# A change to a kernel

A Trainium2 kernel in Tile. Each change is traced through the code before it is run; then its result is given, and at the end why.

## The inputs

From the reference program:

~~~python
D_MODEL = 1024
BATCH = 1
SEQ = 512
DEPTH = 1
MEM_LEN = 256
HG_HEADS = 4
HG_KEY_DIM = 128
HG_VAL_DIM = 128
HG_KW = HG_HEADS * HG_KEY_DIM
HG_VW = HG_HEADS * HG_VAL_DIM
HG_CHUNK = 64
ATT_Q_HEADS = 8
ATT_KV_HEADS = 2
ATT_GROUP = ATT_Q_HEADS // ATT_KV_HEADS
ATT_HEAD_DIM = 64
ATT_QW = ATT_Q_HEADS * ATT_HEAD_DIM
ATT_KVW = ATT_KV_HEADS * ATT_HEAD_DIM
WINDOW = 128
ATT_BLOCK = 128
ROPE_THETA = 500000.0
ROT_DIM = ATT_HEAD_DIM // 4
MEM_HEADS = 4
MEM_HEAD_DIM = D_MODEL // MEM_HEADS
D_FF = 2816
CONV_WIDTH = 3
NORM_EPS = 1e-6
IN_SPLITS = (HG_KW, HG_KW, HG_KW, HG_VW, HG_VW, ATT_QW, ATT_KVW, ATT_KVW, D_MODEL, D_MODEL)
IN_COLS = sum(IN_SPLITS)
SPLIT_IDX = [int(c) for c in np.cumsum(IN_SPLITS)[:-1]]
DEPTH_2 = 2
N_EVEN = (DEPTH_2 + 1) // 2
N_ODD = DEPTH_2 // 2
POOL_WINDOWS = (2, 4, 8, 16)
POOL_GROUPS = len(POOL_WINDOWS)
POOL_DIM = D_MODEL // 2
POOL_GROUP_DIM = POOL_DIM // POOL_GROUPS
MLA_HEADS = 8
QK_NOPE_DIM = D_MODEL // 16
Q_BLOCK = 128
def setup_inputs(seed=0):
    out = dict(first_inputs(seed))
    for name, value in second_inputs(seed + 1).items():
        if name != "x":
            out[name + "_2"] = value
    return out
def setup_inputs(seed=0):
    import zlib
    import numpy as np
    out = dict(_drawn_inputs(seed))
    spreads = {}
    factors = {'norm_mix': 3.517,
     'hg_norm': 5.359,
     'attn_sink': 64.0,
     'norm_mem': 8.0,
     'norm_mem_kv': 8.0,
     'norm_ffn': 2.682,
     'conv_b': 7.71,
     'a_q_a_norm_2': 8.0,
     'a_kv_a_norm_2': 5.766,
     'a_q_head_norm_2': 8.0,
     'a_k_head_norm_2': 8.0,
     'ffn2_norm_2': 7.688,
     'a_pool_scale_2': 7.448}
    for name, (base, spread) in spreads.items():
        noise = np.random.default_rng([zlib.crc32(name.encode()), seed]).standard_normal(out[name].shape)
        drawn = base * np.exp(spread * noise) if base else spread * noise
        out[name] = __import__('jax').numpy.asarray(drawn.astype(out[name].dtype))
    for name, factor in factors.items():
        out[name] = (out[name] * factor).astype(out[name].dtype)
    return out
~~~

## The kernel

This version passes the check below. Parts that the changes do not touch are left out, as marked.

~~~python
from contextlib import ExitStack
import numpy as np
import concourse.bass as bass
import concourse.tile as tile
from concourse import mybir
from concourse._compat import with_exitstack
F32 = mybir.dt.float32
F32R = mybir.dt.float32r
U8 = mybir.dt.uint8
I32 = mybir.dt.int32
AF = mybir.ActivationFunctionType
ALU = mybir.AluOpType
AX = mybir.AxisListType
S = 512
D = 1024
M = 256
NF = 22
HF = NF // 2
EPS = 1e-6
BIG = 3.0e38
TINY = 2.0 ** -60
LEVELS = (32, 16, 8, 4, 2, 1)
PCOLS = {}
# ... lines 24 to 33 left out
NPAR = _n
CCOLS = {}
# ... lines 36 to 39 left out
NCST = _n
NMSK = 32 * 5
def ts(i, n=128):
    return slice(i * n, (i + 1) * n)
@with_exitstack
def two_blocks(ctx: ExitStack, tc: tile.TileContext, a: dict, out: bass.AP, upto=99):
    nc = tc.nc
    one = ctx.enter_context(tc.tile_pool(name="one", bufs=1))
    wp = ctx.enter_context(tc.tile_pool(name="wp", bufs=3))
    tp = ctx.enter_context(tc.tile_pool(name="tp", bufs=3))
    phase = [one]
    def slot(tag, shape=(128, 512), dt=F32, pool=None):
        return (pool or one).tile(list(shape), dt, tag=tag, name=tag)
    def mslot(i):
        return phase[0].tile([128, 520], F32, tag=f"s{i}", name=f"s{i}")
    def tmp(n=512, dt=F32):
        return tp.tile([128, 520], dt, tag="tmp", name="tmp")[:, :n]
    def ctmp(n=512):
        return phase[0].tile([128, 512], F32, tag="ctmp", name="ctmp", bufs=3)[:, :n]
    pcount = [0]
    banks = [None, 0]
    def set_banks(**bufs):
        if banks[0] is not None:
            banks[0].__exit__(None, None, None)
        banks[0] = tc.tile_pool(name="pp", bufs=1, space=bass.MemoryType.PSUM, reuse_waits="tile")
        banks[1] = banks[0].__enter__()
        banks.append(bufs)
    ctx.callback(lambda: banks[0].__exit__(None, None, None))
    def bank(tag):
        bufs = banks[-1]
        tag = tag if tag in bufs else "pc" if "pc" in bufs else "pg"
        return banks[1].tile([128, 512], F32, tag=tag, name=tag, bufs=bufs[tag])
    def psum():
        return bank("pg")
    def cpsum():
        return bank("pc")
    def npsum():
        return bank("pn")
    def opsum():
        return bank("po")
    par = one.tile([128, NPAR], F32, name="par")
    cst = one.tile([128, NCST], F32, name="cst")
    msk = one.tile([128, NMSK], U8, name="msk")
    nc.sync.dma_start(par, a["par"])
    x = [one.tile([128, 512], F32, name=f"x{c}") for c in range(8)]
    def P(name, i, n=1):
        o = PCOLS[name] + i
        return par[:, o:o + n]
    def C(name, n, i=0):
        o = CCOLS[name] + i
        return cst[:, o:o + n]
# ... lines 91 to 93 left out
    def weights(src, n, view=None):
        extra[1] += 1
        if extra[0] is not None and extra[1] % 5 >= 3:
            pool, sfx, bufs = extra[0], "x", 2
        else:
            pool, sfx, bufs = wp, "", 3
        wr = pool.tile([128, 1024], F32, tag="wr" + sfx, name="wr", bufs=bufs + (sfx == ""))
        wh = pool.tile([128, 1024], F32R, tag="wh" + sfx, name="wh", bufs=bufs)
        wl = pool.tile([128, 1024], F32R, tag="wl" + sfx, name="wl", bufs=bufs)
        nc.sync.dma_start(wr[:, :n] if view is None else view(wr[:, :n]), src)
        nc.scalar.copy(wh[:, :n], wr[:, :n])
        nc.vector.tensor_tensor(wl[:, :n], wr[:, :n], wh[:, :n].bitcast(F32), ALU.subtract)
        return wh, wl
    def mm3(ps, lh, ll, rh, rl, first, last):
        nc.tensor.matmul(ps, lh, rh, start=first, stop=False)
        nc.tensor.matmul(ps, lh, rl, start=False, stop=False)
        nc.tensor.matmul(ps, ll, rh, start=False, stop=last)
    def split(src, ht, lt):
        nc.scalar.copy(ht, src)
        nc.vector.tensor_tensor(lt, src, ht.bitcast(F32), ALU.subtract)
    def split_g(src, g, ht, lt):
        nc.scalar.activation(ht, src, AF.Copy, scale=g)
        nc.vector.scalar_tensor_tensor(lt, src, g, ht.bitcast(F32), ALU.mult, ALU.subtract)
    def unit(w, n, kc, cols=128):
        return weights(w[n], kc * cols, lambda t: t.rearrange("p (k m) -> p k m", k=kc))
    def project(w, n, kc, ah, al, ps=None, cols=128, w0=None):
        wh, wl = unit(w, n, kc, cols) if w0 is None else w0
        ps = psum() if ps is None else ps
        for k in range(kc):
            mm3(ps, wh[:, ts(k, cols)], wl[:, ts(k, cols)], ah[k], al[k], k == 0, k == kc - 1)
        return ps
    def project2(w, n, kc, ah, al):
        wh, wl = weights(w[n:n + 2].rearrange("n p k m -> p n k m"), 2 * kc * 128,
                         lambda t: t.rearrange("p (n k m) -> p n k m", n=2, k=kc))
        res = []
        for j in range(2):
            ps = psum()
            for k in range(kc):
                o = ts(j * kc + k)
                mm3(ps, wh[:, o], wl[:, o], ah[k], al[k], k == 0, k == kc - 1)
            res.append(ps)
        return res
    class Acc:
        def __init__(self, tag):
            self.t = (phase[0] if tag == "acc2" else one).tile([128, 512], F32, tag=tag, name=tag, bufs=1)
            self.n = 0
        def add(self, src, scale=1.0, last=False, n=512, eng=None):
            if self.n == 0:
                nc.scalar.activation(self.t[:, :n], src, AF.Square, scale=scale)
            else:
                q = tmp(n)
                nc.scalar.activation(q, src, AF.Square, scale=scale)
                (nc.vector if last else eng or nc.gpsimd).tensor_tensor(self.t[:, :n], self.t[:, :n], q, ALU.add)
            self.n += 1
    def keep(n=4):
        keep.i = (keep.i + 1) % 8
        return one.tile([128, 8], F32, tag=f"kp{keep.i}", name="kp")[:, :n]
    keep.i = 0
    def small(n=8):
        return tp.tile([128, 16], F32, tag="sm", name="sm", bufs=12)[:, :n]
    mhalf = one.tile([128, 8], F32, name="mhalf")
    nc.vector.memset(mhalf, -0.5)
    def colsum(src, nt=4, rows=128, ps=None, o=0):
        r = rows if isinstance(rows, slice) else slice(0, rows)
        ps = npsum() if ps is None else ps
        for i in range(nt):
            nc.tensor.matmul(ps[:, o + i:o + i + 1], src[r, ts(i)], ones[r, 0:1], start=True, stop=True)
        return ps
    def rsqrt(ms, n):
        r = keep(n)
        nc.gpsimd.tensor_tensor(r, ms, mhalf[:, :n], ALU.pow)
        return r
    def rstd(src, width, nt=4, rows=128):
        ps = colsum(src, nt, rows)
        ms = small(nt)
        nc.vector.tensor_scalar(ms, ps[:, :nt], 1.0 / width, EPS, ALU.mult, ALU.add)
        return rsqrt(ms, nt)
    def spread_ps(col, nt=4):
        ps = npsum()
        for i in range(nt):
            nc.tensor.matmul(ps[:, ts(i)], col[:, i:i + 1].to_broadcast([128, 128]), ident, start=True, stop=True)
        return ps
    def spread(col, nt=4, tag="rb"):
        ps = spread_ps(col, nt)
        pool, bufs = (one, 2) if tag == "rb" else (phase[0], 1)
        rb = pool.tile([128, 512], F32, tag=tag, name=tag, bufs=bufs)[:, :nt * 128]
        nc.scalar.copy(rb, ps[:, :nt * 128])
        return rb
    xh = [None] * 8
    xl = [None] * 8
    def xtiles(c):
        xh[c] = slot(f"xh{c}", dt=F32R)
        xl[c] = slot(f"xl{c}", dt=F32R)
    class Prep:
        def __init__(self, gain, i0=0):
            self.gain, self.i0 = gain, i0
            self.acc = Acc("acc")
        def operand(self, c):
            xtiles(c)
            split_g(x[c], P(self.gain, self.i0 + c), xh[c], xl[c])
        def __call__(self, c):
            self.operand(c)
            self.acc.add(x[c], last=c == 7)
        def finish_col(self):
            self.col = rstd(self.acc.t, D)
        def finish_row(self):
            self.rb = spread(self.col)
    def hslot(i):
        return slot(f"hh{i}", dt=F32R), slot(f"hl{i}", dt=F32R)
    def residual(ps, c, rb=None, f=1.0):
        if rb is None:
            nc.vector.tensor_tensor(x[c], x[c], ps, ALU.add)
        else:
            t = tmp()
            nc.vector.scalar_tensor_tensor(t, ps, f, rb, ALU.mult, ALU.mult)
            nc.vector.tensor_tensor(x[c], x[c], t, ALU.add)
    def ffn(prep, gate, up, goff, uoff, wd, factor, nxt, conv=False):
        for half in range(2):
            hh, hl = [], []
            for j in range(HF):
                n = half * HF + j
                pg = project(gate, goff + n, 8, xh, xl)
                if n == 0:
                    prep.finish_col()
                pu = project(up, uoff + n, 8, xh, xl)
                if n == 0:
                    prep.finish_row()
                rb = prep.rb
                if conv:
                    g = tmp(514)
                    nc.gpsimd.memset(g[:, 0:1], 0.0)
                    nc.gpsimd.memset(g[:, 513:514], 0.0)
                    nc.vector.tensor_tensor(g[:, 1:513], pg, rb, ALU.mult)
                    y = ctmp()
                    nc.scalar.activation(y, g[:, 0:512], AF.Identity, scale=P("conv_w", n), bias=P("conv_b", n))
                    for k in (1, 2):
                        nc.vector.scalar_tensor_tensor(
                            y, g[:, k:k + 512], P("conv_w", 22 * k + n), y, ALU.mult, ALU.add)
                else:
                    y = ctmp()
                    nc.vector.tensor_tensor(y, pg, rb, ALU.mult)
                nc.scalar.activation(y, y, AF.Silu)
                nc.vector.tensor_tensor(y, y, pu, ALU.mult)
                h, l = hslot((half * HF + j) % 12)
                split(y, h, l)
                hh.append(h)
                hl.append(l)
            for c in range(8):
                ps = psum()
                for k0, k1 in ((0, 6), (6, HF)):
# ... lines 244 to 246 left out
                    for k in range(k0, k1):
                        mm3(ps, wh[:, ts(k - k0)], wl[:, ts(k - k0)], hh[k], hl[k], k == 0, k == HF - 1)
                residual(ps, c, prep.rb, factor)
                if half == 1:
                    nxt(c)
    def dump():
        for c in range(8):
            nc.sync.dma_start(out[ts(c)], x[c])
    def steps(gen, n):
        for _ in range(n):
            if next(gen, gen) is gen:
                return
    mixers = tc.tile_pool(name="mix", bufs=1)
    phase[0] = mixers.__enter__()
    set_banks(pg=3, pc=4, po=1)
    QR, FZF, FZB, GR, QA, KA, VA, GTR, GTA = 0, 4, 8, 12, 16, 20, 21, 22, 30
    win = a["w_in"]
# ... lines 264 to 270 left out
    nc.sync.dma_start(cst, a["cst"])
    posi = slot("hh0", dt=I32)
    nc.sync.dma_start(posi, bass.AP(a["positions"].tensor, 0, [[0, 128], [1, 512]]))
    nc.scalar.copy(small(8), mhalf)
    prep = Prep("norm_mix")
    for c in range(8):
        prep.operand(c)
    for c in range(8):
        prep.acc.add(x[c], eng=nc.vector)
    ps_ka = project(win, KA, 8, xh, xl, w0=w_ka)
    prep.finish_col()
    ps_va = project(win, VA, 8, xh, xl, w0=w_va)
    prep.finish_row()
    rb, rcol = prep.rb, prep.col
    cos, sin = slot("hl6"), slot("hl7")
    ang, kq, ta = ctmp(), ctmp(), ctmp()
    nc.vector.tensor_copy(ang, posi)
# ... lines 288 to 300 left out
    lbt = one.tile([128, 32], F32, name="lbt")
# ... lines 302 to 315 left out
    tinyc = one.tile([128, 1], F32, name="tinyc")
    nc.vector.memset(tinyc, TINY)
    nsink = one.tile([128, 8], F32, name="nsink")
    nc.vector.tensor_scalar(nsink, P("attn_sink", 0, 8), -1.0, None, ALU.mult)
    scan = phase[0].tile([128, 520], F32, name="scan")
    nc.gpsimd.memset(scan, 1.0)
    nc.gpsimd.memset(scan.rearrange("p (c i) -> p c i", i=65)[:, :, 0:1], 0.0)
    SWAP = [(i + 8) % 16 if i < 16 else i for i in range(32)]
    def rotated(ps, dst):
        t, u = tmp(), tmp()
        nc.vector.tensor_tensor(t, ps, rb, ALU.mult)
        nc.vector.stream_shuffle(u, t, SWAP)
        nc.gpsimd.tensor_tensor(t, t, cos, ALU.mult)
        nc.vector.tensor_tensor(u, u, sin, ALU.mult)
        nc.vector.tensor_tensor(dst, t, u, ALU.add)
    ka, va = slot("hl4"), slot("hl5")
    rotated(ps_ka, ka)
    vt = tmp()
    nc.vector.tensor_tensor(vt, ps_va, rb, ALU.mult)
    ps = opsum()
    for i in range(4):
        nc.tensor.transpose(ps[:, ts(i)], vt[:, ts(i)], ident)
    nc.scalar.copy(va, ps)
    qa = []
    for c in range(4):
        q = slot(f"hl{c}")
        rotated(project(win, QA + c, 8, xh, xl), q)
        qa.append(q)
    mskf = ctmp(NMSK)
    nc.sync.dma_start(mskf, a["msk"])
    nc.vector.tensor_copy(msk, mskf)
    def gla_proj(h):
        b = h % 2
        q = mslot(b)[:, :512]
        t, u = tmp(), tmp()
        nc.vector.tensor_tensor(t, project(win, QR + h, 8, xh, xl), rb, ALU.mult)
        nc.scalar.activation(u, t, AF.Tanh, scale=0.5)
        nc.vector.scalar_tensor_tensor(q, u, 1.0, t, ALU.add, ALU.mult)
        nc.vector.tensor_scalar(q, q, float(0.5 * 128 ** -0.5), None, ALU.mult)
        res = [q]
        yield
        for d, z in ((0, FZF), (1, FZB)):
            t = tmp()
            nc.vector.tensor_tensor(t, project(win, z + h, 8, xh, xl), rb, ALU.mult)
            nc.scalar.activation(t, t, AF.Tanh, scale=0.5)
            i = 4 * d + h
            nc.vector.tensor_scalar(t, t, fa[:, i:i + 1], fb[:, i:i + 1], ALU.mult, ALU.add)
            k = mslot(2 + 2 * d + b)[:, :512]
            nc.vector.tensor_scalar(k, t, -1.0, 1.0, ALU.mult, ALU.add)
            cc = mslot(6 + 2 * d + b)
            cv = cc.rearrange("p (c i) -> p c i", i=65)
            nc.gpsimd.memset(cv[:, :, 0:1], 0.0)
            nc.scalar.activation(cv[:, :, 1:65], t.rearrange("p (c i) -> p c i", i=64), AF.Ln, bias=tinyc)
            nc.vector.tensor_tensor_scan(cc, scan, cc, 0.0, ALU.mult, ALU.add)
            res += [k, cv]
            if d == 1:
                heads[h] = res
            yield
    heads = {}
    def gx():
        return phase[0].tile([128, 512], F32, tag="gx", name="gx", bufs=4)
    def gla_core(h):
        q, kf, cf, kb, cb = heads[h]
        incf, incb = cf[:, :, 1:65], cb[:, :, 0:64]
        s4 = phase[0].tile([128, 2560], F32, tag="big", name="big")
        sd = s4.rearrange("p (a b) -> p a b", b=640)[:, :, 0:128]
        sb = phase[0].tile([128, 128], F32, tag="sb", name="sb", bufs=2)
        sb3 = sb.rearrange("p (a b) -> p a b", b=32)
        def blocks(lt, rt):
            ps = cpsum()
            for i in range(4):
                for j in range(4):
                    o = ts(4 * i + j, 32)
                    nc.tensor.matmul(ps[ts(j, 32), ts(i, 32)], lt[:, o], rt[:, o], start=True, stop=True)
            return ps[:, 0:128]
        ks = ctmp()
        nc.gpsimd.tensor_tensor(ks, kf, kb, ALU.add)
        nc.scalar.copy(sb, blocks(q, ks))
        yield
        for li, m in enumerate(LEVELS):
            nb = 32 // m
            sh = [128, 8, nb, m]
            ka_, qa_ = gx(), gx()
            half = lambda t, s: t.rearrange("p (c b t j) -> p c b t j", c=8, t=2, j=m)[:, :, :, s, :]
            flat = lambda t, s: t.rearrange("p (b t j) -> p b t j", t=2, j=m)[:, :, s, :]
            inner = lambda t, s: t.rearrange("p c (b t j) -> p c b t j", t=2, j=m)[:, :, :, s, :]
            bdf, bdb = [c[:, :, 0:64].rearrange("p c (b j) -> p c b j", j=2 * m)[:, :, :, m:m + 1].to_broadcast(sh)
                        for c in (cf, cb)]
            nc.gpsimd.tensor_tensor(half(ka_, 0), bdf, inner(incf, 0), ALU.subtract)
            nc.gpsimd.tensor_tensor(half(qa_, 1), inner(incf, 1), bdf, ALU.subtract)
            nc.gpsimd.tensor_tensor(half(ka_, 1), inner(incb, 1), bdb, ALU.subtract)
            nc.gpsimd.tensor_tensor(half(qa_, 0), bdb, inner(incb, 0), ALU.subtract)
            nc.scalar.activation(ka_, ka_, AF.Exp)
            nc.scalar.activation(qa_, qa_, AF.Exp)
            nc.vector.tensor_tensor(flat(ka_, 0), flat(ka_, 0), flat(kf, 0), ALU.mult)
            nc.vector.tensor_tensor(flat(ka_, 1), flat(ka_, 1), flat(kb, 1), ALU.mult)
            nc.vector.tensor_tensor(qa_, qa_, q, ALU.mult)
            if m == 32:
                ps = cpsum()
                for i in range(4):
                    for g in range(4):
                        r, cl = ts(4 * i + g, 32), ts(4 * i + (g ^ 1), 32)
                        nc.tensor.matmul(ps[ts(g, 32), ts(i, 32)], ka_[:, r], qa_[:, cl], start=True, stop=True)
                for g in range(4):
                    nc.scalar.copy(sd[ts(g, 32), :, ts(g ^ 1, 32)],
                                   ps[ts(g, 32), 0:128].rearrange("p (a b) -> p a b", b=32))
            else:
# ... lines 423 to 428 left out
        for d, k, cv, inc in ((0, kf, cf, incf), (1, kb, cb, incb)):
            ex = phase[0].tile([128, 16], F32, tag="ex", name="ex", bufs=2)
# ... lines 431 to 440 left out
            nc.scalar.activation(ex, ex, AF.Exp)
            ea, eb = gx(), gx()
            nc.scalar.activation(v3(ea), inc, AF.Exp)
            nc.gpsimd.tensor_tensor(v3(eb), cv[:, :, 64:65].to_broadcast([128, 8, 64]), inc, ALU.subtract)
# ... lines 445 to 451 left out
        ps = cpsum()
        for i in range(4):
            for d in range(2):
                kc, qc = side[d]
                r, cl = (0, 64) if d == 0 else (64, 0)
                nc.tensor.matmul(ps[r:r + 64, ts(i, 64)], kc[:, i * 128 + r:i * 128 + r + 64],
                                 qc[:, i * 128 + cl:i * 128 + cl + 64], start=True, stop=True)
        for r, cl in ((0, 64), (64, 0)):
            nc.scalar.copy(sd[r:r + 64, :, cl:cl + 64], ps[r:r + 64, 0:256].rearrange("p (a b) -> p a b", b=64))
        yield
        for w, eo in ((128, 0), (256, 8)):
# ... lines 463 to 468 left out
            for d in range(2):
# ... lines 470 to 478 left out
                if w == 128:
                    for bb in range(2):
                        ko, qo = (2 * bb, 2 * bb + 1) if d == 0 else (2 * bb + 1, 2 * bb)
                        nc.tensor.matmul(pss[0][:, ts(2 * bb + d)], xx[:, ts(ko)], xx[:, ts(qo)],
                                         start=True, stop=True)
                else:
                    ps = cpsum()
                    ko, qo = (0, 1) if d == 0 else (1, 0)
                    for r in range(2):
                        nc.tensor.matmul(ps[:, ts(r, 256)], xx[:, ts(2 * ko + r)], xx[:, ts(qo, 256)],
                                         start=True, stop=True)
                    o = 2 * ko * 512 + qo * 256
                    nc.scalar.copy(bass.AP(s4.tensor, s4.offset + o, [s4.ap[0], [512, 2], [1, 256]]),
                                   ps.rearrange("p (a b) -> p a b", b=256))
            if w == 128:
                nc.scalar.copy(bass.AP(s4.tensor, s4.offset + 128, [s4.ap[0], [1280, 2], [384, 2], [1, 128]]),
                               pss[0].rearrange("p (a d b) -> p a d b", a=2, d=2))
            yield
        for j in range(4):
            nc.scalar.copy(sd[ts(j, 32), :, ts(j, 32)], sb[ts(j, 32)].rearrange("p (a b) -> p a b", b=32))
        po = cpsum()
        for i in range(4):
            nc.tensor.matmul(po, vr[i][:, ts(h)], s4[:, ts(i, 512)], start=i == 0, stop=i == 3)
        sq = ctmp()
        nc.scalar.activation(sq, po, AF.Square)
        nc.vector.scalar_tensor_tensor(gs[h], po, P("hg_norm", h), gs[h], ALU.mult, ALU.mult)
        rc = rstd(sq, 128)
        yield
# ... lines 507 to 509 left out
    def softmax_tail(p, offs, den, extra=None):
        rd = small(4)
        if extra is not None:
            nc.vector.tensor_tensor(den, den, extra, ALU.add)
        nc.vector.reciprocal(rd, den)
        for i in range(4):
            o0, o1 = offs[i], offs[i + 1]
            nc.vector.tensor_scalar(p[:, o0:o1], p[:, o0:o1], rd[:, i:i + 1], None, ALU.mult)
    def ptile():
        return phase[0].tile([128, 1280], F32, tag="p", name="p", bufs=2)
    def hcols(n=4):
        return [phase[0].tile([128, 4], F32, tag="hc", name="hc", bufs=8) for _ in range(n)]
    woffs = (0, 256, 640, 1024, 1280)
    def window():
        for c in range(4):
            pts = []
            for half in range(2):
                hd = c + 4 * half
# ... lines 528 to 530 left out
                for i in range(4):
                    lo, hi = max(0, i - 1), min(4, i + 2)
                    n = (hi - lo) * 128
                    sc = cpsum()
                    nc.tensor.matmul(sc[:, :n], qa[c][rows, ts(i)], ka[rows, lo * 128:hi * 128],
                                     start=True, stop=True)
                    if i in (1, 2):
                        sv = sc[:, :512].rearrange("p (a b) -> p a b", b=256)[:, :, 0:128]
                        mv = C("wm", 256).rearrange("p (a b) -> p a b", b=128)
                    else:
                        sv = sc[:, 128:256] if i == 0 else sc[:, 0:128]
                        mv = C("wm", 128, 128) if i == 0 else C("wm", 128)
                    nc.vector.tensor_tensor(sv, sv, mv, ALU.min)
                    nc.vector.tensor_reduce(mx[:, i:i + 1], sc[:, :n], AX.X, ALU.max)
                    nc.vector.tensor_scalar(nm[:, i:i + 1], mx[:, i:i + 1], -0.125, nsink[:, hd:hd + 1],
                                            ALU.mult, ALU.min)
                    nc.scalar.activation(p[:, woffs[i]:woffs[i] + n], sc[:, :n], AF.Exp, bias=nm[:, i:i + 1],
                                         scale=0.125, accum_out=den[:, i:i + 1])
                    yield
                nc.scalar.activation(es, nm, AF.Exp, bias=P("attn_sink", hd))
                softmax_tail(p, woffs, den, es)
                pts.append(p)
            po = opsum()
            for i in range(4):
                lo, hi = max(0, i - 1), min(4, i + 2)
                n = (hi - lo) * 128
                pbs = []
                for p in pts:
                    pt = cpsum()
                    for j in range(hi - lo):
                        nc.tensor.transpose(pt[:, ts(j)], p[:, woffs[i] + j * 128:woffs[i] + j * 128 + 128], ident)
                    pb = ctmp()
                    nc.scalar.copy(pb[:, :n], pt[:, :n])
                    pbs.append(pb)
                yield
                for j in range(hi - lo):
                    for half in range(2):
                        o = (lo + j) * 128 + 64 * half
                        nc.tensor.matmul(po[ts(half, 64), ts(i)], va[:, o:o + 64], pbs[half][:, ts(j)],
                                         start=j == 0, stop=j == hi - lo - 1)
            t = slot(f"hh{8 + c}")
            nc.scalar.copy(t, po)
            oa.append(t)
            yield
    oa, sgr, sga, gs = [], [], [], []
    def gate(c, base, dst, tag):
        t = slot(tag)
        nc.vector.tensor_tensor(t, project(win, base + c, 8, xh, xl), rb, ALU.mult)
        nc.scalar.activation(t, t, AF.Tanh, scale=0.5)
        dst.append(t)
    def swish2(c):
        t, u = slot(f"hl{8 + c}"), tmp()
        nc.vector.tensor_tensor(t, project(win, GR + c, 8, xh, xl), rb, ALU.mult)
        nc.scalar.activation(u, t, AF.Tanh, scale=0.5)
        nc.vector.scalar_tensor_tensor(t, u, 1.0, t, ALU.add, ALU.mult)
        gs.append(t)
    wgen = window()
    vps = [psum(), psum(), psum(), opsum()]
    for k2 in range(4):
        wh, wl = weights(a["w_in_v"][0][:, 2 * k2:2 * k2 + 2], 1024, lambda t: t.rearrange("p (k m) -> p k m", m=512))
        for kk in range(2):
            k = 2 * k2 + kk
            for i in range(4):
                nc.tensor.matmul(vps[i], xh[k][:, ts(i)], wh[:, ts(kk, 512)], start=k == 0, stop=False)
                nc.tensor.matmul(vps[i], xl[k][:, ts(i)], wh[:, ts(kk, 512)], start=False, stop=False)
                nc.tensor.matmul(vps[i], xh[k][:, ts(i)], wl[:, ts(kk, 512)], start=False, stop=k == 7)
    vr = []
    for i in range(4):
        v = mslot(10 + i)[:, :512]
        nc.scalar.activation(v, vps[i], AF.Copy, scale=rcol[:, i:i + 1])
        vr.append(v)
    pg = gla_proj(0)
# ... lines 603 to 605 left out
    def fillers():
        for h in range(4):
# ... lines 608 to 614 left out
            if h < 2:
                for c in range(4):
                    gate(4 * h + c, GTR, sgr, f"hh{4 * h + c}")
                    yield
        for c in range(8):
            gate(c, GTA, sga, f"hl{c}")
            yield
    def cores():
        for h in range(4):
            yield from gla_core(h)
# ... lines 625 to 634 left out
    for c, t in enumerate(oa):
        h, l = slot(f"xh{c}", dt=F32R), slot(f"xl{c}", dt=F32R)
        split(t, h, l)
        yh.append(h)
        yl.append(l)
    for c in range(0, 8, 2):
        for j, ps in enumerate(project2(a["w_br_att"], c, 4, yh[:4], yl[:4])):
            nc.vector.scalar_tensor_tensor(sga[c + j], sga[c + j], 1.0, ps, ALU.add, ALU.mult)
    for c, t in enumerate(gs):
        h, l = slot(f"xh{4 + c}", dt=F32R), slot(f"xl{4 + c}", dt=F32R)
        split(t, h, l)
        yh.append(h)
        yl.append(l)
    kmh, kml = [], []
    macc = Acc("acc2")
    for c2 in range(4):
        t = mslot(c2)[:, :512]
        nc.sync.dma_start(t.rearrange("p (k m) -> p k m", k=2),
                          a["mem"][c2 * 256:(c2 + 1) * 256].rearrange("(k p) m -> p k m", p=128))
        h, l = hslot(8 + c2)
        for j in range(2):
            c = 2 * c2 + j
            o = ts(j, 256)
            split_g(t[:, o], P("norm_mem_kv", c), h[:, o], l[:, o])
            macc.add(t[:, o], n=256, last=c == 7)
            kmh.append(h[:, o])
            kml.append(l[:, o])
    mh, ml = [], []
    for c in range(0, 8, 2):
        for j, ps in enumerate(project2(a["w_br_rec"], c, 4, yh[4:], yl[4:])):
            t = sgr[c + j]
            nc.vector.scalar_tensor_tensor(t, t, 1.0, ps, ALU.add, ALU.mult)
            nc.gpsimd.tensor_tensor(t, t, sga[c + j], ALU.add)
            u = tmp()
            nc.scalar.activation(u, t, AF.Copy, scale=0.5)
            h, l = hslot(c + j)
            split(u, h, l)
            mh.append(h)
            ml.append(l)
    prep = Prep("norm_mem")
    for c in range(8):
        if c == 0:
            kcol = rstd(macc.t, D, nt=2)
        if c == 2:
            krb = spread(kcol, nt=2, tag="rb2")
        residual(project(a["w_mix_out"], c, 8, mh, ml), c)
        prep(c)
    if upto == 1:
        dump()
        mixers.__exit__(None, None, None)
        return
    km = []
    for c in range(8):
        if c % 2 == 0:
            kt = mslot(4 + c // 2)[:, :512]
        ps = psum()
        project(a["w_mem_k"], c, 8, kmh, kml, ps=ps[:, :256])
        nc.vector.tensor_tensor(kt[:, ts(c % 2, 256)], ps[:, :256], krb, ALU.mult)
        km.append(kt[:, ts(c % 2, 256)])
    vm = [[None, None], [None, None]]
    def mem_values(nn):
        vps = [psum() for _ in range(2)]
        for k2 in range(4):
            wh, wl = weights(a["w_mem_v"][nn][:, 2 * k2:2 * k2 + 2], 1024,
                             lambda t: t.rearrange("p (k m) -> p k m", m=512))
            for kk in range(2):
                k = 2 * k2 + kk
                for i in range(2):
                    nc.tensor.matmul(vps[i], kmh[k][:, ts(i)], wh[:, ts(kk, 512)], start=k == 0, stop=False)
                    nc.tensor.matmul(vps[i], kml[k][:, ts(i)], wh[:, ts(kk, 512)], start=False, stop=False)
                    nc.tensor.matmul(vps[i], kmh[k][:, ts(i)], wl[:, ts(kk, 512)], start=False, stop=k == 7)
            if k2 < 3:
                yield
        for i in range(2):
            v = mslot(8 + 2 * nn + i)[:, :512]
            nc.scalar.activation(v, vps[i], AF.Copy, scale=kcol[:, i:i + 1])
            vm[nn][i] = v
        yield
    moffs = (0, 256, 512, 768, 1024)
    oh, ol, qm = [], [], []
    def mem_q(c):
        q = mslot(c % 4)[:, :512]
        nc.vector.tensor_tensor(q, project(a["w_mem_q"], c, 8, xh, xl), prep.rb, ALU.mult)
        qm.append(q)
    def mem_head(hd):
        p = ptile()
        nm, den = hcols(2)
        for i in range(4):
            sc = cpsum()
            for j in range(2):
                nc.tensor.matmul(sc[:, :256], qm[2 * hd + j][:, ts(i)], km[2 * hd + j], start=j == 0, stop=j == 1)
            nc.vector.tensor_reduce(nm[:, i:i + 1], sc[:, :256], AX.X, ALU.max)
            nc.vector.tensor_scalar(nm[:, i:i + 1], nm[:, i:i + 1], -0.0625, None, ALU.mult)
            nc.scalar.activation(p[:, ts(i, 256)], sc[:, :256], AF.Exp, bias=nm[:, i:i + 1], scale=0.0625,
                                 accum_out=den[:, i:i + 1])
            if i % 2:
                yield
        softmax_tail(p, moffs, den)
        yield
        pts = []
        for mt in range(2):
            pt = cpsum()
            for i in range(4):
                nc.tensor.transpose(pt[:, ts(i)], p[:, i * 256 + mt * 128:i * 256 + mt * 128 + 128], ident)
            pb = gx()
            nc.scalar.copy(pb, pt)
            pts.append(pb)
            yield
        for j in range(2):
            col = hd * 256 + j * 128
            po = cpsum()
            for mt in range(2):
                nc.tensor.matmul(po, vm[col // 512][mt][:, col % 512:col % 512 + 128], pts[mt],
                                 start=mt == 0, stop=mt == 1)
            h, l = hslot(2 * hd + j)
            split(po, h, l)
            oh.append(h)
            ol.append(l)
            yield
    prep.finish_col()
    steps(mem_values(0), 99)
    prep.finish_row()
    mem_q(0)
    mem_q(1)
    def fillers():
        for c in range(2, 5):
            mem_q(c)
            yield
        g = mem_values(1)
        for _ in range(2):
            steps(g, 2)
            yield
        for c in range(5, 8):
            mem_q(c)
            yield
    fill = fillers()
    for hd in range(4):
        g = mem_head(hd)
        while True:
            if next(g, g) is g:
                break
            if next(g, g) is g:
                break
            steps(fill, 1)
    prep = Prep("norm_ffn")
    for c in range(8):
        residual(project(a["w_mem_o"], c, 8, oh, ol), c)
        prep(c)
    if upto == 2:
        dump()
    mixers.__exit__(None, None, None)
    if upto == 2:
        return
    class Prep2(Prep):
        def __init__(self):
            self.acc = Acc("acc")
            self.acc2 = Acc("acc2")
            self.gg = one.tile([128, 8], F32, name="gg")
            nc.vector.tensor_tensor(self.gg, P("final_norm", 0, 8), P("ffn1_norm_2", 0, 8), ALU.mult)
        def __call__(self, c):
            xtiles(c)
            split_g(x[c], self.gg[:, c:c + 1], xh[c], xl[c])
            self.acc.add(x[c], last=c == 7)
            self.acc2.add(x[c], scale=P("final_norm", c), last=c == 7)
        def finish_col(self):
            self.r1 = r1 = rstd(self.acc.t, D)
            ps = colsum(self.acc2.t)
            ms = small(4)
            nc.vector.tensor_tensor(ms, r1, r1, ALU.mult)
            nc.vector.tensor_tensor(ms, ms, ps[:, :4], ALU.mult)
            nc.vector.tensor_scalar(ms, ms, 1.0 / D, EPS, ALU.mult, ALU.add)
            self.col = keep(4)
            nc.vector.tensor_tensor(self.col, r1, rsqrt(ms, 4), ALU.mult)
        def finish_row(self):
            self.rb = spread(self.col)
            rb1 = spread(self.r1, tag="rb2")
            for c in range(8):
                nc.vector.scalar_tensor_tensor(x[c], x[c], P("final_norm", c), rb1, ALU.mult, ALU.mult)
    def network():
        pool = tc.tile_pool(name="net", bufs=1, reuse_waits="tile")
        phase[0] = extra[0] = pool.__enter__()
        set_banks(pg=7, pn=1)
        return pool
    def network_end(pool):
        pool.__exit__(None, None, None)
        extra[0] = None
# ... lines 821 to 823 left out
    prep = nxt
# ... lines 825 to 831 left out
    prep = nxt
# ... lines 833 to 837 left out
    mixers = tc.tile_pool(name="mix2", bufs=1, reuse_waits="tile")
    phase[0] = mixers.__enter__()
    set_banks(pg=2, pc=4, pn=1, po=1)
    zw = a["a_w_in_2"]
    tq, tk, tk2 = mslot(0)[:, :512], mslot(1)[:, :512], mslot(2)[:, :512]
    nc.sync.dma_start(tq, a["rot_q"])
    nc.sync.dma_start(tk[64:128], a["rot_k"][:, 0:512])
    nc.sync.dma_start(tk2[64:128], a["rot_k"][:, 512:1024])
    def latent(n0, nch, gname, tags, accname):
        hs, ls = [], []
        acc = Acc(accname)
        for c in range(nch):
            ps = project(zw, n0 + c, 8, xh, xl)
            h = slot(tags[2 * c], dt=F32R, pool=None if tags[2 * c][0] == "h" else phase[0])
            l = slot(tags[2 * c + 1], dt=F32R, pool=None if tags[2 * c][0] == "h" else phase[0])
            split_g(ps, P(gname, c), h, l)
            acc.add(ps, last=True)
            hs.append(h)
            ls.append(l)
        return hs, ls, acc
    def lat_col(acc, width):
        ps = colsum(acc.t)
        ms = small(4)
        nc.vector.tensor_tensor(ms, r1sq, ps[:, :4], ALU.mult)
        nc.vector.tensor_scalar(ms, ms, 1.0 / width, EPS, ALU.mult, ALU.add)
        c = keep(4)
        nc.vector.tensor_tensor(c, r1, rsqrt(ms, 4), ALU.mult)
        return c
    kvh, kvl, kvacc = latent(7, 2, "a_kv_a_norm_2", ("hh8", "hl8", "hh9", "hl9"), "acc2")
    prep.finish_col()
    r1 = prep.col
    r1sq = keep(4)
    nc.vector.tensor_tensor(r1sq, r1, r1, ALU.mult)
    qh_, ql_, qacc = latent(4, 3, "a_q_a_norm_2", ("hh10", "hl10", "hh11", "hl11", "lh", "ll"), "hh7")
    prep.finish_row()
    kvcol = lat_col(kvacc, 256)
    kps = project(a["a_w_rope_2"], 0, 8, xh, xl)
    kvb = spread(kvcol, tag="rb2")
    kr0, ksq, kr = mslot(3)[:, :512], mslot(4)[:, :512], mslot(5)[:, :512]
    up = slice(64, 128)
    nc.vector.tensor_tensor(kr0[up], kps[up], prep.rb[up], ALU.mult)
    nc.scalar.activation(ksq[up], kr0[up], AF.Square)
    nc.vector.tensor_scalar(kr0[up], kr0[up], P("kh", 0)[up], None, ALU.mult)
    nc.vector.stream_shuffle(kr[up], kr0[up], [(i + 16) % 32 for i in range(32)])
    nc.vector.tensor_tensor(kr0[up], kr0[up], tk[up], ALU.mult)
# ... lines 883 to 889 left out
    wh, wl = weights(a["a_w_kv_v_2"][0], 1024, lambda t: t.rearrange("p (k m) -> p k m", m=512))
    vv = []
    for i in range(4):
        ps = psum()
        for k in range(2):
            mm3(ps, kvh[k][:, ts(i)], kvl[k][:, ts(i)], wh[:, ts(k, 512)], wl[:, ts(k, 512)], k == 0, k == 1)
        v = mslot(6 + i)[:, :512]
        nc.scalar.activation(v, ps, AF.Copy, scale=kvcol[:, i:i + 1])
        vv.append(v)
    pool_in = {}
    def pooled(g):
        w = 2 << g
        ps = project(zw, g, 8, xh, xl)
        u = mslot(10)
        nc.gpsimd.memset(u[:, 0:8], 0.0)
        nc.vector.tensor_tensor(u[:, 8:520], ps, prep.rb, ALU.mult)
        s0 = u
        step = 1
        while step < w:
            s1 = tmp(520)
            if step < 8:
                nc.gpsimd.memset(s1[:, 0:8], 0.0)
# ... lines 912 to 919 left out
        h, l = hslot(g % 2)
        split(u[:, 8:520], h, l)
        pool_in[g] = (h, l)
    coffs = (0, 128, 384, 768, 1280)
    qt, kt, qs, sqs = {}, {}, {}, {}
    def q_proj(hd):
        ps = psum()
        project(a["a_w_q_up_2"], hd, 3, qh_, ql_, ps=ps)
        sq = gx()
        nc.scalar.activation(sq[0:96], ps[0:96], AF.Square)
        t = mslot((1, 2, 3)[hd % 3])[:, :512]
        nc.vector.scalar_tensor_tensor(t, ps, P("qh", 0), tq, ALU.mult, ALU.mult)
        qt[hd], sqs[hd] = t, [sq]
    def k_proj(pr):
        ps = project(a["a_w_kv_k_2"], pr, 2, kvh, kvl)
        for half in range(2):
            hd = 2 * pr + half
            t = mslot((11, 12, 13, 14)[hd % 4])[:, :512]
            nc.vector.tensor_tensor(t[0:64], ps[ts(half, 64)], kvb[ts(half, 64)], ALU.mult)
            sq = gx()
            nc.scalar.activation(sq[0:64], t[0:64], AF.Square)
            kt[hd] = t
            sqs[hd, 1] = sq
    def norm_col(hd):
        pc = colsum(sqs[hd][0], rows=96)
        colsum(sqs[hd, 1], rows=64, ps=pc, o=4)
        ms = small(8)
        nc.vector.tensor_tensor(ms[:, 0:4], qcol2, pc[:, 0:4], ALU.mult)
        nc.vector.tensor_tensor(ms[:, 4:8], pc[:, 4:8], krs, ALU.add)
        nc.vector.tensor_scalar(ms, ms, 1.0 / 96, EPS, ALU.mult, ALU.add)
        rr = phase[0].tile([128, 8], F32, tag="rr", name="rr", bufs=4)
        nc.gpsimd.tensor_tensor(rr, ms, mhalf[:, :8], ALU.pow)
        qs[hd] = rr
    def norm_row(hd):
        rr = qs[hd]
        c = phase[0].tile([128, 4], F32, tag="qs", name="qs", bufs=4)
        nc.vector.tensor_tensor(c, rr[:, 0:4], qcol, ALU.mult)
        nc.vector.tensor_scalar(c, c, float(96 ** -0.5), None, ALU.mult)
        qs[hd] = c
        pk = spread_ps(rr[:, 4:8])
        t = kt[hd]
        nc.vector.scalar_tensor_tensor(t[0:64], t[0:64], P("kh", 0)[0:64], pk[0:64], ALU.mult, ALU.mult)
        nc.vector.tensor_tensor(t[up], kr[up], pk[up], ALU.mult)
    ath, atl = [None] * 8, [None] * 8
    soft = {}
    def score(hd, i):
        if hd not in soft:
            soft[hd] = (phase[0].tile([128, 1280], F32, tag="p", name="p", bufs=3), *hcols(2))
        p, nm, den = soft[hd]
        n = (i + 1) * 128
        sc = cpsum()
        nc.tensor.matmul(sc[:, :n], qt[hd][:, ts(i)], kt[hd][:, :n], start=True, stop=True)
        nc.vector.tensor_tensor(sc[:, ts(i)], sc[:, ts(i)], C("wm", 128, 128), ALU.min)
        nc.vector.tensor_reduce(nm[:, i:i + 1], sc[:, :n], AX.X, ALU.max)
        nc.vector.tensor_scalar(nm[:, i:i + 1], nm[:, i:i + 1], qs[hd][:, i:i + 1], -1.0, ALU.mult, ALU.mult)
        nc.scalar.activation(p[:, coffs[i]:coffs[i] + n], sc[:, :n], AF.Exp, bias=nm[:, i:i + 1],
                             scale=qs[hd][:, i:i + 1], accum_out=den[:, i:i + 1])
    pos = {}
    def value(pr, j):
        if j == 0:
            pos[pr] = opsum()
        po, pbs = pos[pr], []
        for half in range(2):
            p = soft[2 * pr + half][0]
            pt = cpsum()
            for i in range(j, 4):
                nc.tensor.transpose(pt[:, ts(i)], p[:, coffs[i] + j * 128:coffs[i] + j * 128 + 128], ident)
            pb = ctmp()
            nc.scalar.copy(pb[:, j * 128:], pt[:, j * 128:])
            pbs.append(pb)
        for half in range(2):
            nc.tensor.matmul(po[ts(half, 64), j * 128:], vv[j][:, ts(2 * pr + half, 64)], pbs[half][:, j * 128:],
                             start=j == 0, stop=j == 3)
        if j == 3:
            c = 4 + pr
            ath[c], atl[c] = hslot(c)
            split(po, ath[c], atl[c])
    def pool_out(g):
        wph, wpl = weights(a["a_w_pool_2"][:, g], 128)
        ps = psum()
        mm3(ps, wph[:, :128], wpl[:, :128], *pool_in[g], True, True)
        ath[g], atl[g] = hslot(g)
        split_g(ps, P("a_pool_scale_2", g), ath[g], atl[g])
    k_proj(0)
    q_proj(0)
# ... lines 1005 to 1046 left out
    for c in range(8):
        residual(project(a["a_w_out_2"], c, 8, ath, atl), c)
        nxt(c)
    prep = nxt
# ... lines 1051 to 1058 left out
    prep = nxt
    nxt = Prep("mix_norm_2", 8)
    ffn(prep, a["ffn1_w_gate_2"], a["ffn1_w_up_2"], NF, NF, a["ffn1_w_down_2"][1], 0.5, nxt)
    prep = nxt
    cw = a["c_w_in_2"]
    ch, cl = [], []
    for c in range(8):
        pc = project(cw, 8 + c, 8, xh, xl)
        if c == 0:
            prep.finish_col()
        ph = project(cw, 16 + c, 8, xh, xl)
        if c == 0:
            prep.finish_row()
        rb = prep.rb
# ... lines 1073 to 1082 left out
        pb = project(cw, c, 8, xh, xl)
# ... lines 1084 to 1092 left out
    prep = nxt
    def last(c):
        nc.sync.dma_start(out[ts(c)], x[c])
    ffn(prep, a["ffn2_w_gate_2"], a["ffn2_w_up_2"], NF, NF, a["ffn2_w_down_2"][1], 0.5, last)
    network_end(net)
def _fm(w):
    k, n = w.shape
    return np.ascontiguousarray(w.reshape(k // 128, 128, n // 128, 128).transpose(2, 1, 0, 3))
def _mv(w):
    k, n = w.shape
    return np.ascontiguousarray(w.reshape(k // 128, 128, n // 512, 512).transpose(2, 1, 0, 3))
# ... lines 1104 to 1106 left out
    def put(name, v):
        v = np.asarray(v, f)
        cst[:, CCOLS[name]:CCOLS[name] + v.shape[1]] = v
# ... lines 1110 to 1139 left out
    def put(name, v):
        v = v.reshape(-1, 128).T
        par[:, PCOLS[name]:PCOLS[name] + v.shape[1]] = v
# ... lines 1143 to 1184 left out
def kernel(**inputs):
    import concourse.bacc as bacc
    from concourse.bass_utils import run_bass_kernel_spmd
    arrays = _layout(inputs)
    nc = bacc.Bacc("TRN2", target_bir_lowering=False, num_devices=1, dynamic_dma_scratch_size=1024)
    aps = {k: nc.dram_tensor(f"in_{k}", v.shape, mybir.dt.from_np(v.dtype), kind="ExternalInput").ap()
           for k, v in arrays.items()}
    out = nc.dram_tensor("out_x", (D, S), F32, kind="ExternalOutput").ap()
    with tile.TileContext(nc) as tc:
        two_blocks(tc, aps, out)
    res = run_bass_kernel_spmd(nc, [{f"in_{k}": v for k, v in arrays.items()}], core_ids=[0])
    return np.ascontiguousarray(res.results[0]["out_x"].T)[None]
~~~

## The check

Each version is built for the chip and then run in the instruction-level simulator with its race detector on. The run must end, and the outputs must be finite and agree with the reference within bounds. A version can fail by a data race, a semaphore race, a deadlock, NaN or inf, wrong values, a read of memory that it has not written, or a refusal by the build. The simulator fills memory that was never written with NaN and refuses most reads of bytes that still belong to an earlier tile. Tile gives a tile its slot at its first write; tiles of one tag take their slots in the order in which the code first writes them, while other ready work may be reordered; a deadlock over slots is found when the kernel is built.

## Change 1, to the kernel above

~~~diff
--- before.py
+++ after.py
@@ -372,8 +372,8 @@
                 heads[h] = res
             yield
     heads = {}
-    def gx():
-        return phase[0].tile([128, 512], F32, tag="gx", name="gx", bufs=4)
+    def gx(dt=F32):
+        return phase[0].tile([128, 512], dt, tag="gx", name="gx", bufs=4)
     def gla_core(h):
         q, kf, cf, kb, cb = heads[h]
         incf, incb = cf[:, :, 1:65], cb[:, :, 0:64]
@@ -683,15 +683,20 @@
         dump()
         mixers.__exit__(None, None, None)
         return
+    def rslot(i):
+        return phase[0].tile([128, 520], F32R, tag=f"s{i}", name=f"s{i}")[:, :512]
     km = []
     for c in range(8):
         if c % 2 == 0:
-            kt = mslot(4 + c // 2)[:, :512]
+            kh, kl = rslot(4 + c // 2), slot(f"hl{8 + c // 2}", dt=F32R)
         ps = psum()
         project(a["w_mem_k"], c, 8, kmh, kml, ps=ps[:, :256])
-        nc.vector.tensor_tensor(kt[:, ts(c % 2, 256)], ps[:, :256], krb, ALU.mult)
-        km.append(kt[:, ts(c % 2, 256)])
+        t, o = tmp(256), ts(c % 2, 256)
+        nc.vector.tensor_tensor(t, ps[:, :256], krb, ALU.mult)
+        split(t, kh[:, o], kl[:, o])
+        km.append((kh[:, o], kl[:, o]))
     vm = [[None, None], [None, None]]
+    vml = phase[0].tile([128, 2560], F32R, tag="big", name="big")
     def mem_values(nn):
         vps = [psum() for _ in range(2)]
         for k2 in range(4):
@@ -706,23 +711,25 @@
             if k2 < 3:
                 yield
         for i in range(2):
-            v = mslot(8 + 2 * nn + i)[:, :512]
-            nc.scalar.activation(v, vps[i], AF.Copy, scale=kcol[:, i:i + 1])
-            vm[nn][i] = v
+            vh, vl = rslot(8 + 2 * nn + i), vml[:, ts(2 * nn + i, 512)]
+            split_g(vps[i], kcol[:, i:i + 1], vh, vl)
+            vm[nn][i] = (vh, vl)
         yield
     moffs = (0, 256, 512, 768, 1024)
     oh, ol, qm = [], [], []
     def mem_q(c):
-        q = mslot(c % 4)[:, :512]
-        nc.vector.tensor_tensor(q, project(a["w_mem_q"], c, 8, xh, xl), prep.rb, ALU.mult)
-        qm.append(q)
+        t, h, l = tmp(), rslot(c % 4), slot(f"hh{8 + c % 4}", dt=F32R)
+        nc.vector.tensor_tensor(t, project(a["w_mem_q"], c, 8, xh, xl), prep.rb, ALU.mult)
+        split(t, h, l)
+        qm.append((h, l))
     def mem_head(hd):
         p = ptile()
         nm, den = hcols(2)
         for i in range(4):
             sc = cpsum()
             for j in range(2):
-                nc.tensor.matmul(sc[:, :256], qm[2 * hd + j][:, ts(i)], km[2 * hd + j], start=j == 0, stop=j == 1)
+                h, l = qm[2 * hd + j]
+                mm3(sc[:, :256], h[:, ts(i)], l[:, ts(i)], *km[2 * hd + j], j == 0, j == 1)
             nc.vector.tensor_reduce(nm[:, i:i + 1], sc[:, :256], AX.X, ALU.max)
             nc.vector.tensor_scalar(nm[:, i:i + 1], nm[:, i:i + 1], -0.0625, None, ALU.mult)
             nc.scalar.activation(p[:, ts(i, 256)], sc[:, :256], AF.Exp, bias=nm[:, i:i + 1], scale=0.0625,
@@ -736,16 +743,15 @@
             pt = cpsum()
             for i in range(4):
                 nc.tensor.transpose(pt[:, ts(i)], p[:, i * 256 + mt * 128:i * 256 + mt * 128 + 128], ident)
-            pb = gx()
-            nc.scalar.copy(pb, pt)
+            pb = gx(F32R), gx(F32R)
+            split(pt, *pb)
             pts.append(pb)
             yield
         for j in range(2):
             col = hd * 256 + j * 128
             po = cpsum()
             for mt in range(2):
-                nc.tensor.matmul(po, vm[col // 512][mt][:, col % 512:col % 512 + 128], pts[mt],
-                                 start=mt == 0, stop=mt == 1)
+                mm3(po, *[v[:, ts(col % 512 // 128)] for v in vm[col // 512][mt]], *pts[mt], mt == 0, mt == 1)
             h, l = hslot(2 * hd + j)
             split(po, h, l)
             oh.append(h)
~~~

### Trace

1. The hunks, in order.
 - `gx` gains a `dt` argument: same tag `gx`, same shape [128, 512], 4 buffers.
 - `rslot(i)` is new: tag `s{i}` of `phase[0]`, [128, 520] in F32R.
 - The key loop takes `kh` from `rslot(4 + c // 2)` (s4 to s7) and `kl` from `slot(f"hl{8 + c // 2}", dt=F32R)` (hl8 to hl11, pool `one`). It writes through `tmp(256)` and `split`.
 - `vml` takes tag `big`, [128, 2560] in F32R.
 - `mem_values` writes `vh` in s8 to s11 and `vl` in 512-column pieces of `vml`.
 - `mem_q` takes `t` from `tmp`, `h` in s0 to s3 and `l` in `hh{8 + c % 4}` (hh8 to hh11).
 - `mem_head` computes scores by `mm3`, takes four `gx` tiles in two pairs, and computes values by `mm3`.

2. `gx`. The slot size is 128 x 512 x 4 bytes for either dtype. In `mem_head` each `mt` now takes two tiles, so one head takes four, the whole tag. All four stay live until the `po` matmuls of that head, which need nothing from the next head. The next head's first `gx` write waits for those matmuls. No circle arises here, only less overlap.

3. `rslot`. The tags s4 to s7 last held head tiles (`mslot(2 + 2 * d + b)`, `mslot(6 + 2 * d + b)`), whose readers lie in the mixer part. The memory loads used `mslot(c2)`, s0 to s3, read only by `split_g(t[:, o], ...)` and `macc.add` before the key loop. The shape matches the tag, so the s-tags have ordinary predecessors.

4. `kl` in hl8 to hl11. Who held those tags before? In the memory preparation, `h, l = hslot(8 + c2)` runs for c2 = 0 to 3. `hslot(i)` returns `slot(f"hh{i}", dt=F32R), slot(f"hl{i}", dt=F32R)`. So c2 = 0 gives hh8 and hl8, and c2 = 3 gives hh11 and hl11. Then `kmh.append(h[:, o])` and `kml.append(l[:, o])` keep two views of each. So kmh[0] and kmh[1] are in hh8, kml[0] and kml[1] in hl8, and so on to kml[6] and kml[7] in hl11.

5. Are those tiles dead when `kl` is first written? `project(a["w_mem_k"], c, 8, kmh, kml, ps=ps[:, :256])` runs `mm3(ps, ..., ah[k], al[k], ...)` for k = 0 to 7 at every c. Trip c = 0 is followed by seven more trips that read kml[0] in hl8. `mem_values(0)` and `mem_values(1)` also read it by `kml[k][:, ts(i)]`. The old tile in hl8 therefore has readers well past trip c = 0.

6. How many buffers has the tag? `slot` calls `.tile(list(shape), dt, tag=tag, name=tag)` on `one`, which is opened with `bufs=1`. So hl8 has one slot, and the new `kl` tile and the old `kml` tile cannot both hold it. The old tile is released only after all its accessors, the matmuls of c = 7 and of `mem_values` included. The first write to the new hl8 is the subtract in `split(t, kh[:, o], kl[:, o])` at c = 0, which must wait for that release.

7. Could reordering still let the later readers go first, so that the wait is only long? Follow the resources with numbers. At c = 0, `ps` takes a pg bank, `t` takes a tmp slot, the multiply frees the bank, and `nc.scalar.copy(ht, src)` writes s4. The subtract, reading t0, waits on hl8. So t0 stays held.
 - c = 1: t1 is held by its own subtract into the same `kl`.
 - c = 2: t2 is held, its `kl` being hl9, whose old tile holds kml[2] and kml[3] and has the same late readers.
 - Tag tmp is [128, 520] in pool `tp` with `bufs=3`, so all three slots are now taken. The earlier users of the tag, such as the squares in `Acc.add`, complete on their own and do not help.

8. Middle trip c = 3. The matmuls go into a pg bank freed by c = 0. The multiply `nc.vector.tensor_tensor(t, ps[:, :256], krb, ALU.mult)` first writes t3, which needs t0, t1 or t2 released. Release of t0 or t1 needs its subtract into hl8, and release of t2 its subtract into hl9. So the bank of c = 3 is not evacuated. `set_banks(pg=3, pc=4, po=1)` gives three pg banks: c = 3, c = 4 and c = 5 fill them.

9. Trip c = 6. Its first matmul needs the bank of c = 3. That bank needs the multiply of c = 3, then a tmp slot, then the subtract of c = 0, 1 or 2, then hl8 or hl9 free. hl8 and hl9 are free only after the matmuls of c = 6 read `kml[0]` to `kml[3]`. The circle is closed and does not depend on the order chosen, because pg tiles and tmp tiles are first written in code order. Even with c = 6 past, `mem_values(0)` asks `psum()` after c = 7 and reads the same kml tiles.

10. `l` of `mem_q` in hh8 to hh11. Those hold `kmh`. `mem_q(0)` and `mem_q(1)` run before `fillers()` calls `mem_values(1)`, which still reads `kmh[k]`. So `mem_q(0)`'s low half waits in hh8 for matmuls coded later, and `mem_head(0)` needs that half. Fillers c = 2 to 4 then ask for more tmp slots and pg banks before `mem_values(1)`. With t of c = 0, 1 and 2 held, c = 3 cannot write its t and keeps a bank. The same kind of circle is in reach, after the first.

11. `vml` on tag `big`. The earlier holder is `s4` of `gla_core`, [128, 2560], last read by the `po` matmuls of head 3. Nothing late holds it. Four pieces of 512 columns, ending at 2048, fit in 2560. `split_g(vps[i], ...)` has one PSUM tensor input and one SBUF input on the vector engine, within the one-PSUM-input rule in the Trainium skill's PSUM page.

12. Arithmetic. `mm3` keeps start on the first product of j = 0 and stop on the last product of j = 1, one group per bank region. `ts(col % 512 // 128)` picks columns 0 to 127, 128 to 255 and so on, as `col % 512:col % 512 + 128` did. `split(pt, *pb)` reads PSUM on scalar and vector, which Tile orders. The values would have been sound.

13. Weighing. The layout part is hidden but has no bearing. The key loop asks for the only slots of hl8 to hl11 while the tiles there still have readers in the same loop, and 3 tmp slots with 3 banks cannot run past it. This is certain on every schedule and is met before the `mem_q` fault. A read of foreign bytes would require the slot to be handed over early, which the release rule prevents. The forecast is that the build finds a deadlock over slots.

Verdict before the run: it deadlocks (chance of passing: 3 in 100).

### Result

The version deadlocked.

~~~text
DeadlockException: Deadlock detected!
Tile hl8_4271 (needed by I-4306, InstTensorTensor from kernel.py::113) is waiting for a slot of tag 'hl8' (without tag= or offset=, a tile's tag is its name) of pool 'one' (bufs=1); all of that tag's slots are held by hl8_3704.
Tile hl9_4343 (needed by I-4378, InstTensorTensor from kernel.py::113) is waiting for a slot of tag 'hl9' (without tag= or offset=, a tile's tag is its name) of pool 'one' (bufs=1); all of that tag's slots are held by hl9_3716.
Tile tmp_4410 (needed by I-4411, InstTensorTensor from kernel.py::695) is waiting for a slot of tag 'tmp' (without tag= or offset=, a tile's tag is its name) of pool 'tp' (bufs=3); all of that tag's slots are held by tmp_4303, tmp_4338, tmp_4375.
Tile pg_4488 (needed by I-4495, InstMatmult from kernel.py::108) is waiting for a slot of tag 'pg' (without tag= or offset=, a tile's tag is its name) of pool 'pp' (bufs=3); all of that tag's slots are held by pg_4379, pg_4416, pg_4451.
Tile wh_4589 (needed by I-4592, InstTensorCopy from kernel.py::104) is waiting for a slot of tag 'wh' (without tag= or offset=, a tile's tag is its name) of pool 'wp' (bufs=3); all of that tag's slots are held by wh_4490, wh_4525, wh_4571.
Tile wr_4695 (needed by I-4698, InstDMACopy from kernel.py::103) is waiting for a slot of tag 'wr' (without tag= or offset=, a tile's tag is its name) of pool 'wp' (bufs=4); all of that tag's slots are held by wr_4588, wr_4606, wr_4624, wr_4658.
If the tiles on a line above must be live at the same time, raise bufs= for their tag or give some of them another tag.
  line 1199, in kernel: with tile.TileContext(nc) as tc:
~~~

## Trying a fix

Steps 5 to 9 found it: `hl8_3704` and `hl9_3716` are old `kml` tiles, `tmp_4303`, `tmp_4338` and `tmp_4375` belong to trips 0 to 2, `tmp_4410` to trip 3, `pg_4488` to trip 6. Step 10's slip in hh8 to hh11 needs the same cure.

~~~diff
--- before.py
+++ after.py
@@ -689,5 +689,5 @@
     for c in range(8):
         if c % 2 == 0:
-            kh, kl = rslot(4 + c // 2), slot(f"hl{8 + c // 2}", dt=F32R)
+            kh, kl = rslot(4 + c // 2), slot(f"hl{c}", dt=F32R)
         ps = psum()
         project(a["w_mem_k"], c, 8, kmh, kml, ps=ps[:, :256])
@@ -719,5 +719,5 @@
     oh, ol, qm = [], [], []
     def mem_q(c):
-        t, h, l = tmp(), rslot(c % 4), slot(f"hh{8 + c % 4}", dt=F32R)
+        t, h, l = tmp(), rslot(c % 4), slot(f"hh{c}", dt=F32R)
         nc.vector.tensor_tensor(t, project(a["w_mem_q"], c, 8, xh, xl), prep.rb, ALU.mult)
         split(t, h, l)
~~~

hl0, hl2, hl4, hl6 and hh0 to hh7 last held `ml` and `mh`, whose readers end with the `w_mix_out` loop. Their next holders are `ol` and `oh`. Head hd writes `hslot(2 * hd + j)` only after its own scores, the last readers of these low halves, so no circle appears. No space is added. The remaining risk is an unseen second fault in the four `gx` tiles per head or in the split arithmetic. Chance of passing: 90 in 100.

The patched version passed the check.

The run confirms the forecast: with hl0, hl2, hl4, hl6 and hh0 to hh7 the build orders everything and the outputs agree, though nothing was run on a chip. The patch cures the fault and keeps every part of the change. The low halves now wait for the readers of `ml` and `mh`, which are all coded earlier. The `mem_q` hunk was not run alone, so its need rests on step 10 and not on a run.

## Why change 1 failed

The check states that a tile gets its slot at its first write. The message shows the rest: where all slots of the tag are held, as in the one slot of hl8, that write waits until the old tile has had its last use. Before the change the projected keys and queries went only into `mslot` tags, whose earlier tiles had no reader left in the key loop, so hh8 to hh11 and hl8 to hl11 could stay with `kmh` and `kml`.

On a chip. The build stops while the instructions are being ordered, so no program exists and nothing reaches a chip.

The trace in hindsight. The forecast was right. Steps 4 to 9 decided it. Steps 8 and 9 answer the question of step 7 about reordering from the code, and the message shows the same chain from `hl8_4271` to `pg_4488`. Step 10 names a second fault, hh8 to hh11 under `kmh`; no run showed it, since the build stopped with the key loop already closed in a circle. The patched version lacks it: `slot(f"hh{c}", dt=F32R)` uses hh0 to hh7, last held by `mh`. The pass also bears out steps 2, 11 and 12 on `gx`, `vml` and the arithmetic.

To carry over. When a change puts a new tile on an existing tag, list the uses of the older tile whose slot it must take. If any is coded after the new tile's first write, follow what the waiting write holds up, such as temporaries and banks, until it blocks that use or the use is reached.
